# A change to a kernel

A Trainium2 kernel in Tile. Each change is traced through the code before it is run; then its result is given, and at the end why.

## The inputs

From the reference program:

~~~python
D_MODEL = 1024
BATCH = 1
SEQ = 256
DEPTH = 1
CHUNK = 64
N_META = 16
Q_BLOCK = 128
HEAD_DIM = 64
N_HEADS_FOX = 8
N_HEADS_SB = 8
WIDTH_FOX = N_HEADS_FOX * HEAD_DIM
WIDTH_SB = N_HEADS_SB * HEAD_DIM
D_FF = 2816
CONV_WIDTH = 3
EPS = 1e-6
SPLIT_SIZES = (WIDTH_FOX, WIDTH_FOX, WIDTH_FOX, N_HEADS_FOX,
               WIDTH_SB, WIDTH_SB, WIDTH_SB, D_MODEL, D_MODEL)
PROJ_WIDTH = sum(SPLIT_SIZES)
SPLIT_POINTS = tuple(sum(SPLIT_SIZES[:i + 1]) for i in range(len(SPLIT_SIZES) - 1))
PLE_DIM = 256
N_DIFF_HEADS = 8
DIFF_HEAD_DIM = 64
DIFF_V_DIM = 2 * DIFF_HEAD_DIM
N_RET_HEADS = 4
RET_KEY_DIM = 128
RET_VAL_DIM = 2 * RET_KEY_DIM
D_FF_2 = 4 * D_MODEL
RET_CHUNK = 128
DIFF_QK_W = N_DIFF_HEADS * 2 * DIFF_HEAD_DIM
DIFF_V_W = N_DIFF_HEADS * DIFF_V_DIM
RET_QK_W = N_RET_HEADS * RET_KEY_DIM
RET_V_W = N_RET_HEADS * RET_VAL_DIM
D_IN = sum(IN_SPLITS)
_drawn_inputs = setup_inputs
def setup_inputs(seed=0):
    out = dict(first_inputs(seed))
    for name, value in second_inputs(seed + 1).items():
        if name != "x":
            out[name + "_2"] = value
    return out
def setup_inputs(seed=0):
    import zlib
    import numpy as np
    out = dict(_drawn_inputs(seed))
    spreads = {}
    factors = {'conv_b': 3.039,
     'g_mix_2': 5.298,
     'lam_q1_2': 200.0,
     'lam_k1_2': 5.993,
     'lam_q2_2': 40.84,
     'lam_k2_2': 23.877,
     'g_diff_sub_2': 190.3,
     'g_ret_sub_2': 37.996,
     'g_mlp_2': 13.837,
     'g_ple_2': 200.0,
     'w_ple_gate_2': 31.568,
     'p_2': 8.0,
     'w_ple_2': 8.0}
    for name, (base, spread) in spreads.items():
        noise = np.random.default_rng([zlib.crc32(name.encode()), seed]).standard_normal(out[name].shape)
        drawn = base * np.exp(spread * noise) if base else spread * noise
        out[name] = __import__('jax').numpy.asarray(drawn.astype(out[name].dtype))
    for name, factor in factors.items():
        out[name] = (out[name] * factor).astype(out[name].dtype)
    return out
~~~

## The kernel

This version passes the check below. Parts that the changes do not touch are left out, as marked.

~~~python
from contextlib import ExitStack
import numpy as np
import concourse.bass as bass
import concourse.bass_isa as bass_isa
import concourse.tile as tile
from concourse import mybir
from concourse._compat import with_exitstack
F32 = mybir.dt.float32
F32R = mybir.dt.float32r
BF16 = mybir.dt.bfloat16
AF = mybir.ActivationFunctionType
ALU = mybir.AluOpType
AX = mybir.AxisListType
PSUM = bass.MemoryType.PSUM
P = 128
D = 1024
KD = D // P
L1 = 272
T0 = 14
NQ = L1 - T0
N2 = 256
FF1 = 2816
KF1 = FF1 // P
DOWN = ((0, 6), (6, 8), (14, 8))
FF2 = 4096
KF2 = FF2 // P
EPS = 1e-6
NEG = -1.0e30
BIG = 2.0 ** 120
LAM_INIT = 0.2
SLAB = 8 * 264
SIGMOID = "sigmoid_and_others"
EXP_LN = "natural_log_exp_and_others"
AHEAD = 2
RAW = 5
WARM = 10
TOK1 = ((0, 128), (128, 128), (256, 16))
TOKQ = ((0, 86), (86, 86), (172, 86))
TOK2 = ((0, 128), (128, 128))
def f32(ap):
    return ap.bitcast(F32)
class Weights:
    def __init__(self, nc, raw, hi, lo, plan):
        self.nc, self.rawp, self.hip, self.lop = nc, raw, hi, lo
        self.plan = plan
        self.raw, self.parts = {}, {}
        self.loaded = 0
        self.units = 0
        self.todo = []
        self.at = 0
    def load(self, upto):
        while self.loaded < min(upto, 2 * len(self.plan)):
            i, half = divmod(self.loaded, 2)
            src, nk, ncol = self.plan[i]
            k0, k1 = (nk // 2, nk) if half else (0, nk // 2)
            t = self.rawp.tile([P, SLAB // 2], F32, tag="raw", name="raw")
            v = t[:, :(k1 - k0) * ncol].rearrange("p (k c) -> p k c", k=k1 - k0)
            self.nc.sync.dma_start(v, src[k0 * P:k1 * P, :].rearrange("(k p) c -> p k c", p=P))
            self.raw[self.loaded] = t
            self.loaded += 1
    def split_unit(self):
# ... lines 62 to 64 left out
        _, nk, ncol = self.plan[i]
        if half == 0:
            self.parts[i] = (self.hip.tile([P, SLAB], F32R, tag="whi", name="whi"),
                             self.lop.tile([P, SLAB], F32R, tag="wlo", name="wlo"))
# ... lines 69 to 71 left out
        a, b = k0 * ncol, k1 * ncol
        w = self.raw.pop(self.units)[:, :b - a]
        self.nc.scalar.activation(hi[:, a:b], w, AF.Copy)
        self.todo.append((lo[:, a:b], w, hi[:, a:b]))
        self.units += 1
    def finish(self):
        for lo, w, hi in self.todo:
            self.nc.vector.tensor_tensor(lo, w, f32(hi), ALU.subtract)
        self.todo = []
        self.load(self.units + RAW)
    def start(self, n=None):
        lead = self.units - 2 * self.at
        for _ in range(min(2 * AHEAD - lead, n or (2 if lead < 2 else 1))):
            self.split_unit()
    def pump(self, n=None):
        self.start(n)
        self.finish()
    def next(self):
        i = self.at
        while self.units < 2 * (i + 1):
            self.split_unit()
            self.finish()
        self.at = i + 1
        _, nk, ncol = self.plan[i]
        hi, lo = self.parts.pop(i)
        return (hi[:, :nk * ncol].rearrange("p (k c) -> p k c", k=nk),
                lo[:, :nk * ncol].rearrange("p (k c) -> p k c", k=nk))
class Side:
    def __init__(self):
        self.evacs, self.first = [], []
        self.active, self.queue = [], []
        self.clock = 0
        self.due = 0
    def add(self, gen, gap=2.0):
        self.queue.append((gen, gap))
    @staticmethod
    def step(gens):
        keep = []
        for g in gens:
            try:
                next(g)
                keep.append(g)
            except StopIteration:
                pass
        return keep
    def evac(self):
        self.first = self.step(self.first)
        keep = []
        for stage, g in sorted(self.evacs, key=lambda e: e[0]):
            if self.step([g]):
                keep.append((stage + 1, g))
        self.evacs = keep
    def tick(self):
        self.clock += 1
        self.active = self.step(self.active)
        if self.queue and self.clock >= self.due:
            g, gap = self.queue.pop(0)
            self.due = max(self.due + gap, self.clock + gap - 0.75)
            self.active += self.step([g])
    def flush(self):
        while self.evacs:
            self.evac()
    def drain(self):
        while self.queue or self.active:
            self.tick()
# ... lines 137 to 141 left out
):
    nc = tc.nc
    ctx.enter_context(tc.manual_schedule())
    cp = ctx.enter_context(tc.tile_pool(name="const", bufs=1))
    up = ctx.enter_context(tc.tile_pool(name="act", bufs=1))
    rawp = ctx.enter_context(tc.tile_pool(name="rawp", bufs=RAW))
    hip = ctx.enter_context(tc.tile_pool(name="hip", bufs=3))
    lop = ctx.enter_context(tc.tile_pool(name="lop", bufs=3))
    tp = ctx.enter_context(tc.tile_pool(name="tmp", bufs=2))
    sp = ctx.enter_context(tc.tile_pool(name="small", bufs=2))
    mmp = ctx.enter_context(tc.tile_pool(name="mm", bufs=4, space=PSUM))
    atp = ctx.enter_context(tc.tile_pool(name="at", bufs=4, space=PSUM))
    V, A, T, G = nc.vector, nc.scalar, nc.tensor, nc.gpsimd
    w_in, w_in_2 = w_in[0], w_in_2[0]
    plan = []
    def cols(w, c0, n, k0=0, nk=KD):
        plan.append((w[k0 * P:(k0 + nk) * P, c0:c0 + n], nk, n))
    def all_cols(w, c0, width, step=256, nk=KD):
        for c in range(c0, c0 + width, step):
            cols(w, c, step, 0, nk)
# ... lines 162 to 176 left out
        for k, nk in DOWN:
# ... lines 178 to 190 left out
    all_cols(w_ple_gate[0], 0, D)
    ws = Weights(nc, rawp, hip, lop, plan)
    side = Side()
    def unit(tag, dtype=F32, shape=(P, KD, N2)):
        return up.tile(list(shape), dtype, tag=tag, name=tag)
    tab = cp.tile([P, 256], F32, name="tab")
    ident, ntri = tab[:, 0:128], tab[:, 128:256]
    misc = unit("ple", shape=(P, 2048))
    grow = misc[:, 0:512].rearrange("p (a c) -> p a c", a=4)
    gc = cp.tile([P, 256], F32, name="gc")
# ... lines 201 to 209 left out
    A.dma_start(htok2[0:16, :], x0[240:256, :])
    ws.load(1)
    nc.sync.dma_start(htok[16:128, 0, half:], x0[0:112, half:])
    A.dma_start(htok[:, 1, half:], x0[112:240, half:])
    ws.load(RAW)
    A.preload_act_table_set(EXP_LN)
    for r0, ap in ((0, g_mix[0]), (8, g_diff[0]), (9, g_ret[0].rearrange("h (a p) -> (h a p)", p=P)),
# ... lines 217 to 225 left out
    dist = cp.tile([P, 384], F32, name="dist")
    G.dma_start(dist, table[:, 1092:1476])
    bf = cp.tile([8, 1], F32, name="bf")
    G.dma_start(bf, b_forget.rearrange("a h -> h a"))
    lamv = cp.tile([1, 4, 64], F32, name="lamv")
    for i, ap in enumerate((lam_q1, lam_q2, lam_k1, lam_k2)):
        G.dma_start(lamv[:, i, :], ap)
    ones = cp.tile([P, P], F32, name="ones")
    nones = cp.tile([P, P], F32, name="nones")
    trir = cp.tile([P, P], F32R, name="trir")
    ss0 = cp.tile([P, 3], F32, name="ss0")
    epsc = cp.tile([P, 1], F32, name="epsc")
    ccol = cp.tile([P, 3, 8], F32, name="ccol")
    identb = cp.tile([P, P], BF16, name="identb")
    maskb = cp.tile([P, 2, 418], BF16, name="maskb")
# ... lines 241 to 247 left out
    def bank(pool, tag):
        return pool.tile([P, 512], F32, tag=tag, name=tag)
    def at():
        return bank(atp, "at")
    def mm():
        return bank(mmp, "mm")
    def mul(o, a, b):
        V.tensor_tensor(o, a, b, ALU.mult)
    def add(o, a, b):
        V.tensor_tensor(o, a, b, ALU.add)
    def stt(o, a, s, b, op0=ALU.mult, op1=ALU.mult):
        V.scalar_tensor_tensor(out=o, in0=a, scalar=s, in1=b, op0=op0, op1=op1)
    def split(hi, lo, src):
        A.activation(hi, src, AF.Copy)
        V.tensor_tensor(lo, src, f32(hi), ALU.subtract)
    def split_gain(hi, lo, src, g):
        A.activation(hi, src, AF.Identity, scale=g)
        stt(lo, src, g, f32(hi), ALU.mult, ALU.subtract)
    def mm3(ps, sh, sl, mh, ml, first, last, part=None):
        if part != 1:
            T.matmul(ps, sh, mh, start=first, stop=False)
            T.matmul(ps, sl, mh, start=False, stop=False)
        if part != 0:
            T.matmul(ps, sh, ml, start=False, stop=last)
    def feat_tile(ps, W, c, m, X, k, kx, s0, n, first, last, part=None):
        mm3(ps[:m, :n], W[0][:, k, c:c + m], W[1][:, k, c:c + m],
            X[0](kx)[:, s0:s0 + n], X[1](kx)[:, s0:s0 + n], first, last, part)
    def token_tile(ps, X, W, kx, k, t, first, last, part=None):
        ts = slice(t * P, (t + 1) * P)
        hi, lo = X[0](kx)[:, ts], X[1](kx)[:, ts]
        if part != 1:
            T.matmul(ps[:, 0:256], hi, W[0][:, k, :], start=first, stop=False)
            T.matmul(ps[:, 0:256], hi, W[1][:, k, :], start=False, stop=False)
        if part != 0:
            T.matmul(ps[:, 0:256], lo, W[0][:, k, :], start=False, stop=last)
    def chunks(hi, lo):
        return (lambda k: hi[:, k, :]), (lambda k: lo[:, k, :])
    def rstd_narrow(ss, rows, c, invn, cap=False):
        y0 = sp.tile([P, 16], F32, tag="ny", name="ny")[:rows, :c]
        t = sp.tile([P, 16], F32, tag="nt", name="nt")[:rows, :c]
        y = sp.tile([P, 16], F32, tag="nr", name="nr")[:rows, :c]
        hv = sp.tile([P, 16], F32, tag="nh", name="nh")[:rows, :c]
        if cap:
            v = sp.tile([P, 16], F32, tag="nv", name="nv")[:rows, :c]
            keep = sp.tile([P, 16], F32, tag="nk", name="nk")[:rows, :c]
# ... lines 293 to 295 left out
            low = sp.tile([P, 16], F32, tag="nl", name="nl")[:rows, :c]
# ... lines 297 to 299 left out
            A.activation(y0, v, AF.Ln)
            V.tensor_scalar(out=hv, in0=v, scalar1=-0.5, scalar2=None, op0=ALU.mult)
        else:
            A.activation(y0, ss, AF.Ln, bias=epsc[:rows, 0:1], scale=invn)
            V.tensor_scalar(out=hv, in0=ss, scalar1=-0.5 * invn, scalar2=-0.5 * EPS, op0=ALU.mult,
                            op1=ALU.add)
        A.activation(y0, y0, AF.Exp, scale=-0.5)
        if c <= 3:
            for i in range(c):
                stt(t[:, i:i + 1], y0[:, i:i + 1], y0[:, i:i + 1], hv[:, i:i + 1])
        else:
            mul(t, y0, y0)
            mul(t, t, hv)
        stt(y, t, 1.5, y0, ALU.add, ALU.mult)
        if cap:
            mul(y, y, keep)
        return y
    class Sums:
        def __init__(self, toks, count=KD, new=None, acc=False, early=False, mixed=False):
            self.toks, self.left, self.ps, self.new = toks, count, None, new or at
            self.acc, self.early, self.mixed, self.held = acc, early, mixed, None
        def tile(self, n):
            if self.acc and self.held is None:
                self.held = tp_tile("acc", n)
                return self.held
            return tp_tile("sq", n)
        def columns(self, sq):
            first = self.ps is None
            if first:
                self.ps = self.new()
            for i, (t0, n) in enumerate(self.toks):
                T.matmul(self.ps[:n, i:i + 1], sq[:, t0:t0 + n], ones[:, 0:1],
                         start=first and i == 0, stop=self.left == 0, skip_group_check=True)
        def add(self, sq):
            self.left -= 1
            if self.acc and self.left:
                if sq is not self.held:
                    eng = G if self.mixed and self.left % 2 else V
                    eng.tensor_tensor(self.held, self.held, sq, ALU.add)
                if self.left == 1 and self.early:
                    self.columns(self.held)
                return
            if self.acc and not self.early:
                self.columns(self.held)
            self.columns(sq)
        def rstd(self, invn=1.0 / D):
            rows = max(n for _, n in self.toks)
            n = len(self.toks)
            return rstd_narrow(self.ps[:rows, :n], rows, n, invn)
    def bcast(ps, y, toks):
        for i, (t0, n) in enumerate(toks):
            T.matmul(ps[:, t0:t0 + n], y[0:n, i:i + 1].to_broadcast([n, P]), ident[0:n, 0:n],
                     start=True, stop=True)
    def tp_tile(tag, n):
        if tag == "acc":
            return tp.tile([P, NQ], F32, tag="acc", name="acc", bufs=2)[:, :n]
        if n <= L1:
            return tp.tile([P, L1], F32, tag="s", name=tag, bufs=8)[:, :n]
        return tp.tile([P, 418], F32, tag="b", name=tag, bufs=7)[:, :n]
    def period(gen=None, split=True):
        if split:
            ws.start()
        side.evac()
        if gen is not None:
            side.evacs.append((0, gen))
        side.tick()
        if split:
            ws.finish()
    def feat_tiles(slabs, X, s0, n):
        for _ in range(slabs):
            W = ws.next()
            for c in range(0, W[0].shape[2] - W[0].shape[2] % P, P):
                yield lambda ps, k, nk, part=None, W=W, c=c: feat_tile(
                    ps, W, c, P, X, k, k, s0, n, k == 0, k == nk - 1, part)
    def token_tiles(slabs, X):
        for _ in range(slabs):
            W = ws.next()
            for t in range(2):
                yield lambda ps, k, nk, part=None, W=W, t=t: token_tile(
                    ps, X, W, k, k, t, k == 0, k == nk - 1)
    def linear(tiles, nk, evac, wave=0, make=None, sums=None, after=None, settle=9, hold=0, pump=(2, 4)):
        j = 0
        if wave:
            for _ in range(settle):
                if side.evacs:
                    side.evac()
            got = [next(tiles) for _ in range(wave)]
            pss = [mm() for _ in got]
            sqs = []
            for k in range(nk):
                if make is not None:
                    sqs.append(make(k))
                for part in ((0, 1) if make is not None else (None,)):
                    for ps, f in zip(pss, got):
                        f(ps, k, nk, part)
                if sums is not None and k:
                    sums.add(sqs[k - 1])
                if make is None and k in pump:
                    ws.pump(1)
                if k == nk - 2:
                    side.flush()
            if sums is not None:
                sums.add(sqs[nk - 1])
            if after is not None:
                side.first = side.step([after])
            for ps in pss:
                side.evacs.append((0, evac(ps, j)))
                side.tick()
                j += 1
            if after is None:
                side.evac()
                ws.pump()
        for f in tiles:
            ps = mm()
            for k in range(nk):
                f(ps, k, nk)
                if k == 4 and side.first:
                    side.first = side.step(side.first)
            period(evac(ps, j), j + 1 != hold)
            j += 1
    def deep(groups, kall, X, n, evac, hold=False):
        side.flush()
        for g in range(groups):
            pss = [mm(), mm()]
            for k0 in range(0, kall, 8):
                W = ws.next()
                nk = min(8, kall - k0)
                for t in range(2):
                    for k in range(nk):
                        feat_tile(pss[t], W, t * P, P, X, k, k0 + k, 0, n,
                                  k0 + k == 0, k0 + k == kall - 1)
                    last = k0 + nk == kall
                    period(evac(pss[t], 2 * g + t) if last else None,
                           not hold or not last or 2 * g + t + 1 < 2 * groups)
    R = cp.tile([P, KD, NQ], F32, name="R")
    xh = unit("xh", F32R, (P, KD, L1))
    xl = unit("xl", F32R, (P, KD, L1))
    X1 = chunks(xh, xl)
    zb = cp.tile([P, 512], BF16, name="zb")
    V.memset(zb, 0.0)
    ps = mm()
    for _ in range(WARM):
        T.matmul(ps, zb[:, 0:P], zb, start=True, stop=True)
# ... lines 443 to 450 left out
    def head_transpose(k):
        ps = at()
        ks = slice(k * P, (k + 1) * P)
        T.transpose(ps[:, 0:128], htok[:, 0, ks], ident)
        T.transpose(ps[:, 128:256], htok[:, 1, ks], ident)
        T.transpose(ps[:, 256:272], htok2[0:16, ks], ident[0:16, 0:16])
        return ps
    heads = {}
    junk = unit("u3", shape=(P, 2, D))
    def sumsq(o, src, acc):
        V.tensor_tensor_reduce(out=o, in0=src, in1=src, op0=ALU.mult, op1=ALU.add, scale=1.0,
                               scalar=0.0, accum_out=acc)
    sumsq(junk[0:16, 1], htok2[0:16, :], ss0[0:16, 2:3])
    def head_high(k):
        A.activation(xh[:, k, :], heads[k][:, 0:L1], AF.Identity, scale=gc[:, k:k + 1])
    def head_make(k):
# ... lines 467 to 474 left out
        stt(xl[:, k, :], heads[k][:, 0:L1], gc[:, k:k + 1], f32(xh[:, k, :]), ALU.mult, ALU.subtract)
        A.activation(R[:, k, :], heads.pop(k)[:, T0:L1], AF.Copy)
        if k in (0, 4, 6):
            ws.split_unit()
        if k == 7:
            sumsq(junk[:, 1], htok[:, 1, :], ss0[:, 1:2])
            A.activation(junk[:, 0], htok[:, 0, :], AF.Square, accum_out=ss0[:, 0:1])
        if k in (1, 5, 7):
            ws.finish()
    rb = up.tile([P, L1], F32, tag="rbA", name="rb")
    rb8 = up.tile([P, NQ], F32, tag="rbB", name="rb8")
    def first_stats():
        y = rstd_narrow(ss0, P, 3, 1.0 / D)
        yield
        ps = at()
        bcast(ps, y, TOK1)
        A.activation(rb, ps[:, :L1], AF.Copy)
        A.activation(rb8, ps[:, T0:L1], AF.Copy, scale=0.125)
    def set_up():
        A.activation(maskb.rearrange("p a c -> p (a c)"), mask32, AF.Copy)
        A.activation(identb, ident, AF.Copy)
        A.activation(trir, ntri, AF.Copy)
        ps = at()
        T.transpose(ps[:, 32:73], grow[0:41, 1, :], ident[0:41, 0:41])
        T.transpose(ps[:, 73:161], grow[0:88, 2, :], ident[0:88, 0:88])
        T.transpose(ps[:, 161:249], grow[0:88, 3, :], ident[0:88, 0:88])
        A.activation(gc[:, 32:249], ps[:, 32:249], AF.Copy)
        V.tensor_scalar(out=gc[:, 40:41], in0=gc[:, 40:41], scalar1=1.0 - LAM_INIT, scalar2=None,
                        op0=ALU.mult)
        yield
    nlam = cp.tile([P, 1], F32, name="nlam")
    def lam_task():
        t = sp.tile([1, 2, 64], F32, tag="lt", name="lt")
        s = sp.tile([1, 4], F32, tag="ls", name="ls")
        mul(t, lamv[:, 0:2, :], lamv[:, 2:4, :])
        V.tensor_reduce(out=s[:, 0:2], in_=t, axis=AX.X, op=ALU.add)
        A.activation(s[:, 0:2], s[:, 0:2], AF.Exp)
        V.tensor_tensor(s[:, 2:3], s[:, 1:2], s[:, 0:1], ALU.subtract)
        V.tensor_scalar(out=s[:, 3:4], in0=s[:, 2:3], scalar1=-LAM_INIT, scalar2=None, op0=ALU.add)
        yield
        ps = at()
        T.matmul(ps[:, 0:1], ones[0:1, :], s[0:1, 3:4], start=True, stop=True)
        V.tensor_copy(nlam, ps[:, 0:1])
    G_MIX, G_DIFF, G_RET, G_MLP, G_PLE, G_FIN = 32, 40, 41, 49, 57, 65
    CW, CB = (73, 117, 161), 205
    def g1(i):
        return gc[:, i:i + 1]
# ... lines 522 to 527 left out
    def ev_v(ps, c, fox):
        vf = tp_tile("vf", L1)
        mul(vf, ps[:, :L1], rb)
        yield
# ... lines 532 to 537 left out
        if fox:
# ... lines 539 to 541 left out
            A.activation(vext2[:, 2 * c + 1, 64:128], pt[0:16, 320:384], AF.Copy)
        else:
            A.activation(vb[:, :, c * P:(c + 1) * P], v, AF.Copy)
            A.activation(vb2[:, c * P:(c + 1) * P], pt[0:16, 256:384], AF.Copy)
    def ev_f(ps):
        nx = tp_tile("fn", L1)[0:8]
        t = tp_tile("ft", L1)[0:8]
        mul(nx, ps[0:8, :L1], rb[0:8, :])
        V.tensor_scalar(out=nx, in0=nx, scalar1=-1.0, scalar2=bf, op0=ALU.mult, op1=ALU.subtract)
        A.activation(t, nx, AF.Abs)
        A.activation(t, t, AF.Exp, scale=-1.0)
        A.activation(t, t, AF.Ln, bias=1.0)
        yield
        stt(nx, nx, 0.0, t, ALU.max, ALU.add)
        V.tensor_tensor_scan(out=t, data0=nx, data1=nx, initial=0.0, op0=ALU.add, op1=ALU.bypass)
# ... lines 557 to 563 left out
    def ev_k(k):
        def go(ps, c):
            mul(k[:, c, :], ps[:, :L1], rb)
            yield
        return go
    def ev_q(q, task, gap):
        def go(ps, c):
            mul(q[:, c, :], ps[:, :NQ], rb8)
            side.add(task(c), gap)
            yield
        return go
    ROWS = (slice(0, 64), slice(64, 128))
    def scores(S, m, k, q, c):
        for i in range(2):
            T.matmul(S[i][:, 0:418], identb, maskb[:, m, :], start=True, stop=False,
                     skip_group_check=True)
        for o, kk, qq in ((slice(0, 258), slice(0, 128), slice(0, 258)),
                          (slice(258, 402), slice(128, 256), slice(114, 258)),
                          (slice(402, 418), slice(256, 272), slice(242, 258))):
            for i, r in enumerate(ROWS):
                T.matmul(S[i][0:kk.stop - kk.start, o], k[r, c, kk], q[r, c, qq], start=False,
                         stop=kk.stop == 272, skip_group_check=True)
    def fox(c):
        heads = (2 * c, 2 * c + 1)
        S = [at(), at()]
        scores(S, 0, ka, qa, c)
        yield
        mx = []
        for i, h in enumerate(heads):
            m = tp_tile("m", NQ)
            V.tensor_scalar(out=m, in0=S[i][:, 0:258], scalar1=ccol[:, 0, h:h + 1], scalar2=None,
                            op0=ALU.add)
            stt(m[:, 114:258], S[i][:, 258:402], ccol[:, 1, h:h + 1], m[:, 114:258], ALU.add, ALU.max)
            stt(m[:, 242:258], S[i][:, 402:418], ccol[:, 2, h:h + 1], m[:, 242:258], ALU.add, ALU.max)
            mx.append(tp_tile("mx", NQ))
            G.partition_all_reduce(mx[i], m, P, bass_isa.ReduceOp.max)
        yield
        yield
        es = []
        for i, h in enumerate(heads):
            e = tp_tile("e", 418)
            for k, (o, n) in enumerate(((0, 258), (258, 144), (402, 16))):
                stt(e[:, o:o + n], S[i][:, o:o + n], ccol[:, k, h:h + 1], mx[i][:, 258 - n:258],
                    ALU.add, ALU.subtract)
            A.activation(e, e, AF.Exp)
            es.append(e)
        yield
        ps = [at(), at()]
        for i, h in enumerate(heads):
            e = es[i]
            T.matmul(ps[i][:, 0:258], vext[:, 0, h, :], e[:, 0:258], start=True, stop=False,
# ... lines 615 to 619 left out
        yield
        po, pd = tp_tile("po", NQ), tp_tile("pd", NQ)
        for i, r in enumerate(ROWS):
            A.activation(po[r], ps[i][r, :NQ], AF.Copy)
            A.activation(pd[r], ps[i][ROWS[1 - i], :NQ], AF.Copy)
# ... lines 625 to 628 left out
    def sbk(c):
        S = [at(), at()]
# ... lines 631 to 633 left out
        for s in S:
            a = tp_tile("e", 418)
            A.activation(a, s[:, 0:418], AF.Abs)
            A.activation(a, a, AF.Exp, scale=-1.0)
            A.activation(a, a, AF.Ln, bias=1.0)
            stt(a, s[:, 0:418], 0.0, a, ALU.max, ALU.add)
            ah, al = [tp.tile([P, 418], F32R, tag="b", name="sp", bufs=7) for _ in range(2)]
            split(ah, al, a)
            parts.append((a, ah, al))
        yield
        for s, (a, ah, al) in zip(S, parts):
# ... lines 645 to 649 left out
        yield
        es = [tp_tile("p", 418) for _ in S]
        for e, s in zip(es, S):
            A.activation(e, s[:, 0:418], AF.Exp)
        ps = at()
        for o, v, x, first in ((slice(0, 258), lambda hs: vb[:, 0, hs], lambda e: e[:, 0:258], True),
                               (slice(114, 258), lambda hs: vb[:, 1, hs], lambda e: e[:, 258:402], False),
                               (slice(242, 258), lambda hs: vb2[:, hs], lambda e: e[0:16, 402:418], False)):
            for i, r in enumerate(ROWS):
                h = 2 * c + i
                T.matmul(ps[r, o], v(slice(h * 64, h * 64 + 64)), x(es[i]), start=first,
# ... lines 661 to 663 left out
    def va_phase():
        W = None
        for i in range(2):
            units = ws.units
            W = W2 = None
            if i == 0:
                pss = [mm(), mm()]
                ws.split_unit()
                ws.finish()
                for k in range(KD):
                    head_make(k)
                    if k == 0:
                        W = ws.next()
                    for part in range(2):
                        for c in range(2):
                            feat_tile(pss[c], W, c * P, P, X1, k, k, 0, L1, k == 0, k == KD - 1,
                                      part)
                side.first = side.step([first_stats()])
                side.add(set_up())
                side.add(lam_task())
                for c in range(2):
                    side.evacs.append((0, ev_v(pss[c], c, True)))
            else:
                W = ws.next()
                for c in range(2):
                    ps = mm()
                    for k in range(KD):
                        feat_tile(ps, W, c * P, P, X1, k, k, 0, L1, k == 0, k == KD - 1)
                    period(ev_v(ps, 2 + c, True))
        ps = mm()
        for k in range(KD):
            feat_tile(ps, W, 256, 8, X1, k, k, 0, L1, k == 0, k == KD - 1)
        period(ev_f(ps))
    def at_offset(evac, j0):
        return lambda ps, j: evac(ps, j + j0)
    va_phase()
    Oh = unit("u2", F32R, (P, KD, NQ))
    Ol = unit("u3", F32R, (P, KD, NQ))
    for i in (0, 2):
        linear(feat_tiles(1, X1, 0, L1), KD, at_offset(ev_k(ka), i))
        linear(feat_tiles(1, X1, T0, NQ), KD, at_offset(ev_q(qa, fox, 4.0), i))
    linear(feat_tiles(2, X1, 0, L1), KD, ev_k(kb))
    linear(feat_tiles(2, X1, T0, NQ), KD, ev_q(qb, sbk, 3.0))
    linear(feat_tiles(2, X1, 0, L1), KD, lambda ps, c: ev_v(ps, c, False))
    ga = unit("u0", shape=(P, KD, NQ))
    gb = unit("u1", shape=(P, KD, NQ))
    def ev_gate(ps, j):
        mul((ga if j < 8 else gb)[:, j % 8, :], ps[:, :NQ], rbq)
        yield
    linear(feat_tiles(8, X1, T0, NQ), KD, ev_gate)
    side.flush()
    side.drain()
    def sigmoids():
        A.preload_act_table_set(SIGMOID)
        for g in (ga, gb):
            for k in range(0, KD, 2):
                A.activation(g[:, k:k + 2, :], g[:, k:k + 2, :], AF.Sigmoid)
                yield
        A.preload_act_table_set(EXP_LN)
    side.active += side.step([sigmoids()])
    def ev_fox(ps, j):
        mul(ga[:, j, :], ps[:, :NQ], ga[:, j, :])
        yield
    xh = unit("xh", F32R, (P, KD, L1))
    xl = unit("xl", F32R, (P, KD, L1))
    X1 = chunks(xh, xl)
    def ev_mix(ps, j):
        t = tp_tile("t", NQ)
        mul(t, ps[:, :NQ], gb[:, j, :])
        add(t, t, ga[:, j, :])
        A.activation(xh[:, j, 0:NQ], t, AF.Copy)
        yield
        V.tensor_tensor(xl[:, j, 0:NQ], t, f32(xh[:, j, 0:NQ]), ALU.subtract)
    OB = (lambda k: Oh[:, 4 + k, :]), (lambda k: Ol[:, 4 + k, :])
    linear(feat_tiles(2, chunks(Oh, Ol), 0, NQ), 4, ev_fox)
    linear(feat_tiles(2, OB, 0, NQ), 4, ev_mix)
    ptok = unit("u4", shape=(P, 2, 256))
    G.dma_start(ptok, p_2[0, 0].rearrange("(t p) c -> p t c", p=P))
    pwr = unit("u0", shape=(P, 2, D))
    G.dma_start(pwr, w_ple[0].rearrange("(k p) c -> p k c", p=P))
    pwh, pwl = unit("u1", F32R, (P, 2, D)), unit("u2", F32R, (P, 2, D))
    pw = unit("u6", F32R, (P, 4, N2))
    ph, pl = pw[:, 0:2, :], pw[:, 2:4, :]
    raw = unit("u7", shape=(P, KD, NQ))
    def ev_raw(n, sums):
        def go(ps, j):
            sq = sums.tile(n)
            A.activation(sq, ps[:, :n], AF.Square)
            A.activation(raw[:, j, 0:n], ps[:, :n], AF.Copy)
            yield
            sums.add(sq)
        return go
    def p_prep():
        for k in range(2):
            ps = at()
            for t in range(2):
                T.transpose(ps[:, t * P:(t + 1) * P], ptok[:, t, k * P:(k + 1) * P], ident)
            yield
            split(ph[:, k, :], pl[:, k, :], ps[:, 0:N2])
        yield
        for k in range(2):
            split(pwh[:, k, :], pwl[:, k, :], pwr[:, k, :])
            yield
    side.add(p_prep())
    sm = Sums(TOKQ, acc=True, early=True)
    linear(feat_tiles(4, X1, 0, NQ), KD, ev_raw(NQ, sm), wave=3, hold=KD)
    side.drain()
    ple = unit("ple", shape=(P, 2, D))
    def residual(sums, after, toks, off, n, gout, gnext, fill):
        side.evac()
        fill(0)
        side.flush()
        y = sums.rstd()
        ws.start(1)
        fill(1)
        pb = at()
        bcast(pb, y, toks)
        fill(2)
        hi = unit("xh", F32R, (P, KD, L1))
        lo = unit("xl", F32R, (P, KD, L1))
        sqs = {}
        def res(k):
            return R[:, k, off:off + n]
        def normed(k, eng):
            t = tp_tile("t", n)
            stt(t, raw[:, k, 0:n], g1(gout + k), pb[:, :n])
            eng.tensor_tensor(res(k), res(k), t, ALU.add)
        def high(k):
            A.activation(hi[:, k, 0:n], res(k), AF.Identity, scale=g1(gnext + k))
            sqs[k] = after.tile(n)
            A.activation(sqs[k], res(k), AF.Square)
        def make(k):
            if k == 0:
                normed(0, V)
                normed(1, G)
                high(0)
            if k + 2 < KD:
                normed(k + 2, G)
            if k + 1 < KD:
                high(k + 1)
            stt(lo[:, k, 0:n], res(k), g1(gnext + k), f32(hi[:, k, 0:n]), ALU.mult, ALU.subtract)
            if k in (4, 6):
                ws.start(1)
            if k in (1, 5, 7):
                ws.finish()
            if k in (0, 1, 5, 6):
                fill(3)
            return sqs[k]
        return chunks(hi, lo), make
    def next_rstd(sums, n, dst, box, table=None):
        y = box["y"] = sums.rstd()
        if table is not None:
            A.preload_act_table_set(table)
        yield
        ps = at()
        bcast(ps, y, sums.toks)
        for d, s in dst:
            A.activation(d, ps[:, :n], AF.Copy, scale=s)
    def ple_filler(W, stages):
        held = []
        def fill(stage):
            if stage == 3:
                dst, src = held.pop(0)
                A.activation(dst, src, AF.Copy)
                return
            for t, c in stages[stage]:
                ps = at() if len(held) < 3 else mm()
                ts, cs = slice(t * P, (t + 1) * P), slice(c, c + 512)
                for k in range(2):
                    mm3(ps, ph[:, k, ts], pl[:, k, ts], W[0][:, k, cs], W[1][:, k, cs], k == 0, k == 1)
                held.append((ple[:, t, cs], ps))
        return fill
    box = {}
    s1 = Sums(TOKQ, acc=True, mixed=True)
    X2, make = residual(sm, s1, TOKQ, 0, NQ, 8, 16, ple_filler(
        (pwh, pwl), ([(0, 0)], [(0, 512)], [(1, 0), (1, 512)])))
    fh = [unit(f"u{i}", F32R) for i in range(3)]
    fl = [unit(f"u{i + 3}", F32R) for i in range(3)]
    rb2 = up.tile([P, NQ], F32, tag="rbC", name="rb2")
    conv = {}
    def ev_conv(ps, j):
        g, i = divmod(j, 2)
        val = g % 2
        f = 2 * (g // 2) + i
        ch = f + KF1 * val
        ur = tp_tile("ur", NQ)
        mul(ur, ps[:, :NQ], rb2)
        t = tp.tile([P, 418], F32, tag="b", name="cv", bufs=7)[:, :N2]
        A.activation(t, ur[:, 2:258], AF.Identity, bias=g1(CB + ch), scale=g1(CW[2] + ch))
        yield
        stt(t, ur[:, 1:257], g1(CW[1] + ch), t, ALU.mult, ALU.add)
        stt(t, ur[:, 0:256], g1(CW[0] + ch), t, ALU.mult, ALU.add)
        if not val:
            A.activation(t, t, AF.Gelu_apprx_tanh)
            conv[f] = t
            return
        yield
        mul(t, t, conv.pop(f))
        A.activation(fh[f // 8][:, f % 8, :], t, AF.Copy)
        yield
        V.tensor_tensor(fl[f // 8][:, f % 8, :], t, f32(fh[f // 8][:, f % 8, :]), ALU.subtract)
    linear(feat_tiles(KF1, X2, 0, NQ), KD, ev_conv, wave=3, make=make, sums=s1,
           after=next_rstd(s1, NQ, [(rb2, 1.0)], box))
    rawt = unit("u7", shape=(P, 2, D))
    ssf = cp.tile([P, 8], F32, name="ssf")
    FX = (lambda k: fh[k // 8][:, k % 8, :]), (lambda k: fl[k // 8][:, k % 8, :])
    def ev_down(ps, c, t):
        A.activation(rawt[:, t, c * 256:(c + 1) * 256], ps[:, 0:256], AF.Copy)
        A.activation(tp_tile("sq", N2), ps[:, 0:256], AF.Square,
                     accum_out=ssf[:, 4 * t + c:4 * t + c + 1])
        yield
    def down_rstd(t):
        ss = sp.tile([P, 1], F32, tag="sf", name="sf")
        V.tensor_reduce(out=ss, in_=ssf[:, 4 * t:4 * t + 4], axis=AX.X, op=ALU.add)
        return rstd_narrow(ss, P, 1, 1.0 / D)
    def down_scale(t, y):
        for i in range(4):
            seg = rawt[:, t, i * 256:(i + 1) * 256]
            if i % 2:
                A.activation(seg, seg, AF.Copy, scale=y)
            else:
                V.tensor_scalar(out=seg, in0=seg, scalar1=y, scalar2=None, op0=ALU.mult)
    side.flush()
    A.preload_act_table_set(EXP_LN)
    for c in range(4):
        pss = [mm(), mm()]
        for k0, nk in DOWN:
            W = ws.next()
            last = k0 + nk == KF1
            if c == 3 and last:
                ws.start(2)
                ws.finish()
            for t in range(2):
                for k in range(nk):
                    token_tile(pss[t], FX, W, k0 + k, k, t, k0 + k == 0, k0 + k == KF1 - 1)
                if c < 3 or not last:
                    period(ev_down(pss[t], c, t) if last else None)
                    continue
                side.flush()
                next(ev_down(pss[t], c, t))
                if t == 0:
                    down_scale(0, down_rstd(0))
# ... lines 906 to 908 left out
    va = unit("u2", shape=(P, 2, D))
    sqs = unit("u3", shape=(P, 2, KD, P))
    r3 = cp.tile([P, 2], F32, name="r3")
    turned = {}
    def turn_raw(t, i):
        turned[t, i] = at()
        for k in range(4):
            c = (4 * i + k) * P
            T.transpose(turned[t, i][:, k * P:(k + 1) * P], rawt[:, t, c:c + P], ident)
    def res(k, t):
        return R[:, k, 2 + t * P:2 + (t + 1) * P]
    def normed(k, t):
        stt(res(k, t), turned[t, k // 4][:, (k % 4) * P:(k % 4 + 1) * P], g1(24 + k), res(k, t),
            ALU.mult, ALU.add)
    def high(k, t):
        A.activation(hi[:, k, t * P:(t + 1) * P], res(k, t), AF.Identity, scale=g1(G_MIX + k))
    def low(k, t):
        ts = slice(t * P, (t + 1) * P)
        stt(lo[:, k, ts], res(k, t), g1(G_MIX + k), f32(hi[:, k, ts]), ALU.mult, ALU.subtract)
    def squares(t, i):
        A.activation(sqs[:, t, 4 * i:4 * i + 4, :],
                     R[:, 4 * i:4 * i + 4, 2 + t * P:2 + (t + 1) * P], AF.Square)
    def mix_sums(t):
        ps = turned[t] = at()
        for i in range(KD):
            T.matmul(ps[:, 0:1], sqs[:, t, i, :], ones[:, 0:1], start=i == 0, stop=i == KD - 1)
    def mix_rstd(t):
        V.tensor_copy(r3[:, t:t + 1], rstd_narrow(turned[t][:, 0:1], P, 1, 1.0 / D))
    def ev_va(ps, c, t):
        A.activation(va[:, t, c * 256:(c + 1) * 256], ps[:, 0:256], AF.Identity, scale=r3[:, t:t + 1])
        yield
    W = [ws.next(), ws.next()]
    wave = [[mm(), mm()], [mm(), mm()]]
    turn_raw(0, 0)
    turn_raw(0, 1)
    y = None
    for t in range(2):
# ... lines 946 to 948 left out
        for k in range(KD):
# ... lines 950 to 956 left out
            if t == 0:
                if k == 1:
                    y = down_rstd(1)
                if k == 2:
                    down_scale(1, y)
            elif k in (2, 5):
                ws.start(1)
            elif k in (4, 7):
                ws.finish()
            for part in range(2):
                for c in range(2):
                    token_tile(wave[t][c], X3, W[c], k, k, t, k == 0, k == KD - 1, part)
            if t == 0 and k in (4, 5):
                turn_raw(1, k - 4)
            if t == 1 and k == 0:
                mix_sums(0)
            if t == 1 and k == 3:
                mix_rstd(0)
            if t == 1 and k == 5:
                next(ev_va(wave[0][0], 0, 0))
                next(ev_va(wave[0][1], 1, 0))
    Rx = R[:, :, 2:258]
    rb3 = up.tile([P, N2], F32, tag="rbA", name="rb3")
    rbn = up.tile([P, N2], F32, tag="rbB", name="rbn")
    rbk = up.tile([P, N2], F32, tag="rbC", name="rbk")
# ... lines 982 to 987 left out
    ya = None
    def ev_to(dst, scale, j0=0, task=None):
        def go(ps, j):
            mul(dst[:, j0 + j, :], ps[:, :N2], scale)
            if task is not None:
                side.add(task(j0 + j), 3.0)
            yield
        return go
    def ev_tokens(dst):
        def go(ps, j):
            c, t = divmod(j, 2)
            A.activation(dst[:, t, c * 256:(c + 1) * 256], ps[:, 0:256], AF.Identity,
                         scale=r3[:, t:t + 1])
            yield
        return go
    ssd = cp.tile([P, 16], F32, name="ssd")
    ssr = cp.tile([P, 8], F32, name="ssr")
    def diff(h):
        al = tp_tile("al", 384)
        A.activation(al, dist, AF.Copy, scale=float(2.0 ** -(h + 1)))
        S = [at(), at()]
# ... lines 1009 to 1012 left out
        yield
        nl = [tp_tile("nl", 384), tp_tile("nl", 384)]
        st = sp.tile([P, 8], F32, tag="st", name="st")
        for c in range(2):
            for t, (a, b) in enumerate(((0, 128), (128, 384))):
                i = 2 * c + t
                V.tensor_tensor_reduce(out=nl[c][:, a:b], in0=S[c][:, a:b], in1=al[:, a:b],
# ... lines 1020 to 1024 left out
        rs = sp.tile([P, 4], F32, tag="rs", name="rs")
        V.reciprocal(rs, st[:, 4:8])
        V.tensor_scalar(out=rs[:, 2:4], in0=rs[:, 2:4], scalar1=nlam, scalar2=None, op0=ALU.mult)
        for t, (a, b) in enumerate(((0, 128), (128, 384))):
            V.tensor_scalar(out=nl[1][:, a:b], in0=nl[1][:, a:b], scalar1=rs[:, 2 + t:3 + t],
                            scalar2=None, op0=ALU.mult)
# ... lines 1031 to 1034 left out
        yield
        aT = tp_tile("aT", 384)
        A.activation(aT, pt[:, 0:384], AF.Copy)
        ps = at()
# ... lines 1039 to 1043 left out
        A.activation(ya[:, :, hs], ps[:, 0:256].rearrange("p (t c) -> p t c", t=2), AF.Copy)
        sq = tp_tile("sq", N2)
        V.tensor_scalar(out=sq, in0=ps[:, 0:256], scalar1=-2.0 ** 64, scalar2=2.0 ** 64, op0=ALU.max,
                        op1=ALU.min)
        yield
        for t in range(2):
            cs = slice(t * P, (t + 1) * P)
            A.activation(sq[:, cs], sq[:, cs], AF.Square, scale=2.0 ** -4,
                         accum_out=ssd[:, 2 * h + t:2 * h + t + 1])
    def scaled(y, r):
        for t in range(2):
            V.tensor_scalar(out=y[:, t, :], in0=y[:, t, :], scalar1=r[:, t:t + 1], scalar2=None,
                            op0=ALU.mult)
    def diff_norm():
        y = rstd_narrow(ssd, P, 16, 2.0, cap=True)
        yield
        ps = {}
        for i in range(10):
# ... lines 1062 to 1067 left out
            if i > 1:
                h = i - 2
                split_gain(yah[:, h, :], yal[:, h, :], ps.pop(i - 1)[:, 0:N2], g1(G_DIFF))
            yield
    def ret_norm():
        for _ in range(3):
# ... lines 1074 to 1076 left out
        for k in range(KD):
            t = tp_tile("t", N2)
            A.activation(t, gr[:, k, :], AF.Sigmoid)
            mul(gr[:, k, :], gr[:, k, :], t)
# ... lines 1081 to 1083 left out
        ps = {}
        for i in range(6):
# ... lines 1086 to 1093 left out
            if i > 1:
                src = ps.pop(i - 1)
                for e in range(2):
                    k = 2 * i - 4 + e
                    t = tp_tile("t", N2)
                    stt(t, src[:, e * N2:(e + 1) * N2], g1(G_RET + k), gr[:, k, :])
                    split(yrh[:, k, :], yrl[:, k, :], t)
            yield
    def ret(h):
        dec = tp_tile("dec", 384)
        G.dma_start(dec, table[:, 1476 + 384 * h:1860 + 384 * h])
        S = at()
        T.matmul(S[:, 0:256], kr[:, h, 0:128], qr[:, h, :], start=True, stop=True)
        T.matmul(S[:, 256:384], kr[:, h, 128:256], qr[:, h, 128:256], start=True, stop=True)
        yield
        s = tp_tile("e", 418)[:, :384]
        mul(s, S[:, 0:384], dec)
        yield
        ps = at()
# ... lines 1113 to 1118 left out
        for t in range(2):
            A.activation(tp_tile("sq", N2), ps[:, t * N2:(t + 1) * N2], AF.Square,
                         accum_out=ssr[:, 2 * h + t:2 * h + t + 1])
        yield
    def mix_rows():
        ps = at()
        bcast(ps, r3, TOK2)
        for dst, scale in ((rbn, -0.125), (rb3, 1.0), (rbk, 128.0 ** -0.5)):
            A.activation(dst, ps[:, :N2], AF.Copy, scale=scale)
        yield
    W = None
    for j in range(4):
        c, t = divmod(j + 4, 2)
        W = W if t else ws.next()
        ps = mm()
# ... lines 1134 to 1171 left out
    def ev_brd(ps, j):
        mul(gate_a[:, j, :], ps[:, :N2], gate_a[:, j, :])
        yield
# ... lines 1175 to 1180 left out
    def ev_brr(ps, j):
        t = tp_tile("t", NQ)[:, :N2]
        mul(t, ps[:, :N2], gate_r[:, j, :])
        add(t, t, gate_a[:, j, :])
        A.activation(mh[:, j, 0:N2], t, AF.Copy)
        yield
        V.tensor_tensor(ml[:, j, 0:N2], t, f32(mh[:, j, 0:N2]), ALU.subtract)
# ... lines 1188 to 1191 left out
    def ev_x(hi, lo, scale, gain, sums, turn=None):
        def go(ps, j):
# ... lines 1194 to 1201 left out
            sq = sums.tile(N2)
# ... lines 1203 to 1210 left out
    linear(feat_tiles(4, chunks(mh, ml), 0, N2), KD, ev_x(xh, xl, None, G_MLP, s2), wave=3)
    gh = [unit(f"u{i}", F32R) for i in (0, 1, 2, 4)]
    gl = [unit(f"u{i}", F32R) for i in (6, 7)]
    rbs = up.tile([P, N2], F32, tag="rbA", name="rbs")
    def ev_ff1(ps, j):
        t = tp_tile("t", NQ)[:, :N2]
        A.activation(t, ps[:, :N2], AF.Relu)
        hi, lo = gh[j // 8][:, j % 8, :], gl[j // 8][:, j % 8, :]
        mul(t, t, t)
        A.activation(hi, t, AF.Copy)
        yield
        V.tensor_tensor(lo, t, f32(hi), ALU.subtract)
    side.evac()
    gl += [unit(t, F32R, (P, KD, L1))[:, :, 0:N2] for t in ("xh", "xl")]
    linear(feat_tiles(16, chunks(xh, xl), 0, N2), KD, ev_ff1, wave=3, settle=0)
    side.flush()
    def square_rb():
        yield from next_rstd(s2, N2, [(rbs, 1.0)], box)
        mul(rbs, rbs, rbs)
# ... lines 1230 to 1233 left out
    def turn(j, r):
        if j == 0:
            ob.extend([at() for _ in range(4)])
        for t in range(2):
            T.transpose(ob[2 * t + j // 4][:, (j % 4) * P:(j % 4 + 1) * P], r[:, t * P:(t + 1) * P],
                        ident)
# ... lines 1240 to 1246 left out
    ssp = cp.tile([P, 8], F32, name="ssp")
    def gate_rstd():
        box["y"] = s3.rstd()
        A.preload_act_table_set(SIGMOID)
        yield
    def ev_ple_gate(ps, j):
        c, t = divmod(j, 2)
        cs = slice(c * 256, (c + 1) * 256)
# ... lines 1255 to 1262 left out
        sq = tp_tile("sq", N2)
# ... lines 1264 to 1268 left out
    linear(token_tiles(4, chunks(xh2, xl2)), KD, ev_ple_gate, wave=3, settle=0, after=gate_rstd())
    for _, gen in side.evacs:
        for _ in gen:
            pass
    ss = sp.tile([P, 2], F32, tag="sf", name="sf")
    V.tensor_reduce(out=ss, in_=ssp.rearrange("p (t c) -> p t c", t=2), axis=AX.X, op=ALU.add)
    y = rstd_narrow(ss, P, 2, 1.0 / D)
    for i in range(4):
        t, cs = i // 2, slice((i % 2) * 512, (i % 2 + 1) * 512)
# ... lines 1278 to 1299 left out
_INS = ['x', 'meta_tokens', 'norm_gains', 'w_in', 'b_forget', 'w_o_fox', 'w_o_sb', 'w_out', 'w_up',
# ... lines 1301 to 1303 left out
_OUTS = [((1, 256, 1024), 'float32')]
def kernel(**inputs):
# ... lines 1306 to 1312 left out
    for name in _INS:
        a = np.ascontiguousarray(inputs[name])
        arrays[f"in_{name}_dram"] = a
        args.append(nc.dram_tensor(f"in_{name}_dram", a.shape, _mybir.dt.from_np(a.dtype), kind="ExternalInput").ap())
    for i, (shape, dtype) in enumerate(_OUTS):
        dt = _mybir.dt.from_np(np.dtype(dtype))
        args.append(nc.dram_tensor(f"out_{i}_dram", shape, dt, kind="ExternalOutput").ap())
# ... lines 1320 to 1324 left out
~~~

## The check

Each version is built for the chip and then run in the instruction-level simulator with its race detector on. The run must end, and the outputs must be finite and agree with the reference within bounds. A version can fail by a data race, a semaphore race, a deadlock, NaN or inf, wrong values, a read of memory that it has not written, or a refusal by the build. The simulator fills memory that was never written with NaN and refuses most reads of bytes that still belong to an earlier tile. Tile gives a tile its slot at its first write; tiles of one tag take their slots in the order in which the code first writes them, while other ready work may be reordered; a deadlock over slots is found when the kernel is built.

## Change 1, to the kernel above

~~~diff
--- before.py
+++ after.py
@@ -333,9 +333,10 @@
         def add(self, sq):
             self.left -= 1
             if self.acc and self.left:
-                if sq is not self.held:
-                    eng = G if self.mixed and self.left % 2 else V
-                    eng.tensor_tensor(self.held, self.held, sq, ALU.add)
+                if self.mixed and self.left % 2 == 0:
+                    self.columns(sq)
+                elif sq is not self.held:
+                    add(self.held, self.held, sq)
                 if self.left == 1 and self.early:
                     self.columns(self.held)
                 return
@@ -377,7 +378,7 @@
             for t in range(2):
                 yield lambda ps, k, nk, part=None, W=W, t=t: token_tile(
                     ps, X, W, k, k, t, k == 0, k == nk - 1)
-    def linear(tiles, nk, evac, wave=0, make=None, sums=None, after=None, settle=9, hold=0, pump=(2, 4)):
+    def linear(tiles, nk, evac, wave=0, make=None, sums=None, after=None, settle=9, hold=0, pump=(2, 4), late=0):
         j = 0
         if wave:
             for _ in range(settle):
@@ -402,6 +403,7 @@
                 sums.add(sqs[nk - 1])
             if after is not None:
                 side.first = side.step([after])
+            ws.pump(late) if late else None
             for ps in pss:
                 side.evacs.append((0, evac(ps, j)))
                 side.tick()
@@ -766,19 +768,18 @@
             yield
     side.add(p_prep())
     sm = Sums(TOKQ, acc=True, early=True)
-    linear(feat_tiles(4, X1, 0, NQ), KD, ev_raw(NQ, sm), wave=3, hold=KD)
+    linear(feat_tiles(4, X1, 0, NQ), KD, ev_raw(NQ, sm), wave=3)
     side.drain()
     ple = unit("ple", shape=(P, 2, D))
     def residual(sums, after, toks, off, n, gout, gnext, fill):
         side.evac()
-        fill(0)
+        fill(2)
         side.flush()
         y = sums.rstd()
-        ws.start(1)
-        fill(1)
+        fill(6)
         pb = at()
         bcast(pb, y, toks)
-        fill(2)
+        fill(7)
         hi = unit("xh", F32R, (P, KD, L1))
         lo = unit("xl", F32R, (P, KD, L1))
         sqs = {}
@@ -790,7 +791,7 @@
             eng.tensor_tensor(res(k), res(k), t, ALU.add)
         def high(k):
             A.activation(hi[:, k, 0:n], res(k), AF.Identity, scale=g1(gnext + k))
-            sqs[k] = after.tile(n)
+            sqs[k] = after.tile(n) if k % 2 == 0 else tp_tile("sq", n)
             A.activation(sqs[k], res(k), AF.Square)
         def make(k):
             if k == 0:
@@ -802,12 +803,12 @@
             if k + 1 < KD:
                 high(k + 1)
             stt(lo[:, k, 0:n], res(k), g1(gnext + k), f32(hi[:, k, 0:n]), ALU.mult, ALU.subtract)
-            if k in (4, 6):
+            if k == 4:
                 ws.start(1)
-            if k in (1, 5, 7):
+            if k == 6:
                 ws.finish()
-            if k in (0, 1, 5, 6):
-                fill(3)
+            if k:
+                fill(2 if k < 3 else 1)
             return sqs[k]
         return chunks(hi, lo), make
     def next_rstd(sums, n, dst, box, table=None):
@@ -819,24 +820,24 @@
         bcast(ps, y, sums.toks)
         for d, s in dst:
             A.activation(d, ps[:, :n], AF.Copy, scale=s)
-    def ple_filler(W, stages):
-        held = []
-        def fill(stage):
-            if stage == 3:
-                dst, src = held.pop(0)
-                A.activation(dst, src, AF.Copy)
-                return
-            for t, c in stages[stage]:
-                ps = at() if len(held) < 3 else mm()
+    def ple_products():
+        for t in range(2):
+            for c in (0, 512):
+                ps = at()
                 ts, cs = slice(t * P, (t + 1) * P), slice(c, c + 512)
                 for k in range(2):
-                    mm3(ps, ph[:, k, ts], pl[:, k, ts], W[0][:, k, cs], W[1][:, k, cs], k == 0, k == 1)
-                held.append((ple[:, t, cs], ps))
-        return fill
+                    for i, (a, b) in enumerate(((ph, pwh), (pl, pwh), (ph, pwl))):
+                        T.matmul(ps, a[:, k, ts], b[:, k, cs], start=k == 0 and i == 0,
+                                 stop=k == 1 and i == 2)
+                        yield
+                A.activation(ple[:, t, cs], ps, AF.Copy)
+    products = ple_products()
+    def fill(n):
+        for _ in range(n):
+            next(products, None)
     box = {}
     s1 = Sums(TOKQ, acc=True, mixed=True)
-    X2, make = residual(sm, s1, TOKQ, 0, NQ, 8, 16, ple_filler(
-        (pwh, pwl), ([(0, 0)], [(0, 512)], [(1, 0), (1, 512)])))
+    X2, make = residual(sm, s1, TOKQ, 0, NQ, 8, 16, fill)
     fh = [unit(f"u{i}", F32R) for i in range(3)]
     fl = [unit(f"u{i + 3}", F32R) for i in range(3)]
     rb2 = up.tile([P, NQ], F32, tag="rbC", name="rb2")
@@ -863,7 +864,7 @@
         yield
         V.tensor_tensor(fl[f // 8][:, f % 8, :], t, f32(fh[f // 8][:, f % 8, :]), ALU.subtract)
     linear(feat_tiles(KF1, X2, 0, NQ), KD, ev_conv, wave=3, make=make, sums=s1,
-           after=next_rstd(s1, NQ, [(rb2, 1.0)], box))
+           after=next_rstd(s1, NQ, [(rb2, 1.0)], box), late=1)
     rawt = unit("u7", shape=(P, 2, D))
     ssf = cp.tile([P, 8], F32, name="ssf")
     FX = (lambda k: fh[k // 8][:, k % 8, :]), (lambda k: fl[k // 8][:, k % 8, :])
~~~

### Trace

**Step 1. The hunks, in order.**
- `Sums.add`: with `mixed` and an even `left`, the square goes to `self.columns(sq)` (PE, an `at` bank). Otherwise `add(self.held, ...)` runs on VectorE. The GpSimd add is gone.
- `linear`: new argument `late`, and `ws.pump(late)` after `side.first` is stepped. It touches tags `raw`, `whi`, `wlo`.
- The `ev_raw` linear loses `hold=KD`, so its last period also splits a weight unit.
- `residual`: stages 0, 1, 2 become `fill(2)`, `fill(6)`, `fill(7)`, and `ws.start(1)` goes.
- `high`: `after.tile(n)` only for even k, else `tp_tile("sq", n)`.
- `make`: start at k 4, finish at k 6, and `fill(2 if k < 3 else 1)` for k ≥ 1.
- `ple_filler` becomes generator `ple_products` (`at` banks, `ph`, `pl`, `pwh`, `pwl`, `ple`), advanced by `fill(n)`.
- The conv linear gets `late=1`.

**Step 2. `Sums.add` by hand.** Does `add` inside the method mean the method itself? A method body does not see class scope, so it resolves to the enclosing `def add(o, a, b)`, a VectorE add.

For `s1`, `left` starts at 8:
- sqs[0] gives 7: it is `held`, nothing is issued.
- sqs[1] gives 6: `columns`, a new bank, start on i = 0.
- sqs[2] gives 5: added into `held`.
- sqs[3] gives 4: columns. sqs[4] gives 3: add. sqs[5] gives 2: columns. sqs[6] gives 1: add, and `early` is false.
- sqs[7] gives 0: `columns(held)`, then `columns(sq)`.

Each square is counted once. For `sm`, `mixed` is false, so all middle adds stay on VectorE and `early` sends `held` at `left == 1`.

**Step 3. The accumulation bits of the `s1` bank.** `start=first and i == 0` clears the bank once. Columns 1 and 2 then find clear bits and overwrite, and later calls accumulate. The Trainium skill's PSUM page states that a `first_mm` matmul clears the whole bank over the quadrants it writes. All three token groups have 86 rows, hence the same three quadrants, and the columns are disjoint. Wave matmuls of other groups go to other tiles, hence other banks. `skip_group_check=True` covers the repeated stop. This is sound.

**Step 4. `high` and the square tiles.** At k = 0 `after.tile` makes `held` (tag `acc`). At even k later it returns `tp_tile("sq", n)`, the same as the odd branch. The tag and the number of `s` tiles do not change. The PE now reads odd squares, but `columns(sqs[k-1])` is issued right after wave k, so each slot comes free as the loop proceeds.

**Step 5. `at` banks.** Four slots. At `fill(2)` the `sm` bank and the first product bank are live. `rstd` reads the `sm` bank. Then come product 1, `pb` and product 2. In the wave, `pb` (last read by `normed(7)` in `make(5)`), the `s1` bank and one or two product banks are live: at most four. Each product's evacuation is issued before the next `at()`, so no cycle appears.

**Step 6. Weight units.** The wave calls `next` for two slabs. `make(4)` splits one unit of the third slab, `make(6)` finishes it, and `pump(1)` does its second half. That is three slabs in three `whi` slots. Later splits need a slab whose matmuls are already issued. `start` caps the lead at `2 * AHEAD`, also in the period without `hold`. The inside of `split_unit` is partly left out, but its calls keep order.

**Step 7. Operands of the products.** `p_prep` has finished at `side.drain()`, so `ph`, `pl`, `pwh`, `pwl` are written. `fh[1]` and `fh[2]` share tags u1 and u2, but their first writes are in `ev_conv` for f ≥ 8, after all product matmuls in code order. Operands are F32R, as in `mm3`. Nothing fails here.

**Step 8. Does the generator finish?** The body has 2 × 2 × 2 × 3 = 24 matmuls, with a `yield` after each. The line `A.activation(ple[:, t, cs], ps, AF.Copy)` comes after the sixth yield of a bank, so it is run by the next call that follows. Numbering the `next` calls:
- `fill(2)`: 1–2, bank (0,0), matmuls 1 and 2.
- `fill(6)`: 3–8. Calls 3–6 complete bank (0,0). Call 7 evacuates it and starts (0,512). Call 8 is its second matmul.
- `fill(7)`: 9–15. Calls 9–12 complete (0,512). Call 13 evacuates it and starts (1,0). Calls 14 and 15 are matmuls 2 and 3.
- `make(0)`: none, since `if k:` is false.
- `make(1)`: 16–17. `make(2)`: 18–19. Call 18 completes (1,0). Call 19 evacuates it and starts (1,512).
- `make(3)` to `make(7)`: calls 20–24. Call 24 issues the sixth matmul of (1,512) and stops at its yield.

The total is 2 + 6 + 7 + 4 + 5 = 24 calls. The last evacuation, `ple[:, 1, 512:1024]`, needs call 25.

**Step 9. Does another line make call 25?** `linear` calls `make(k)` once per k in `range(nk)`, nk = 8. `residual` is invoked once in the printed code. `products` and this `fill` are names new with the change, and every added line is in the diff. No added line advances the generator after the wave, so the copy is not emitted. The replaced code popped four held pairs (`fill(3)` at k 0, 1, 5, 6) and so wrote all four pieces.

**Step 10. Who reads the missing piece?** `ple` is `unit("ple", shape=(P, 2, D))`, sharing tag `ple` (one slot) with `misc`. The new tile owns the slot after its first write, but columns 512–1023 of t = 1 get none. The consumer sits in lines left out (`ev_ple_gate` is partly left out). Its printed loop covers c = 0..3 for both t, which takes in t = 1, columns 512–1023. Those bytes are then unwritten by this tile and hold what `misc` left or the NaN fill.

**Step 11. Weighing.** The changed sums, banks and weight splitting hold. The missing evacuation follows from program text and occurs on every schedule. The forecast is that the first read of `ple[:, 1, 512:]` meets bytes never written under that tile. Less likely, it shows as NaN or wrong numbers. The one uncertainty is that the reading line is not printed.

Verdict before the run: it reads memory that it has not written, or goes out of bounds (chance of passing: 4 in 100).

### Result

The version read memory that it had not written, or went out of bounds.

~~~text
RuntimeError: Attempt to read data for sbuf tensor ple_2626 (id: 267) accessed memory that's uninitialized
~~~

## Trying a fix

Steps 8 to 10 found this fault: the refused read of `ple_2626` is of the tile `ple`, whose last quarter, `ple[:, 1, 512:1024]`, needs call 25 while the schedule makes 24. The repair can supply one more call; `make` can give it inside the wave.

~~~diff
--- before.py
+++ after.py
@@ -809,5 +809,5 @@
                 ws.finish()
             if k:
-                fill(2 if k < 3 else 1)
+                fill(2 if k < 4 else 1)
             return sqs[k]
         return chunks(hi, lo), make
~~~

`make` now advances the generator 2 + 2 + 2 + 1 + 1 + 1 + 1 = 10 times, so with 2 + 6 + 7 the total is 25. Call 24 falls in `make(6)`, and call 25 in `make(7)` issues the last copy and ends the generator, which `next(products, None)` accepts. The fourth product bank is still taken in `make(2)`, so the order of `at` slots is unchanged. A hidden second fault in the later, partly unprinted code is the remaining risk. Chance of passing: 92 in 100.

The patched version passed the check.

The pass confirms that the one missing call was the fault; the patched version was not run on a chip. The patch cures it: the last copy is now emitted, in `make(7)`. No part of the change is given up; matmuls 21 to 24 are each issued one `make` earlier. Raising `fill(7)` to `fill(8)` would also supply the call, untested. The change's other hunks were not tested one by one.

## Why change 1 failed

The rule is from the code: a statement that follows a generator's last reached `yield` does not run until `next` is called again. Before the change, `fill(3)` popped a held pair and copied a whole bank at once, and its four calls wrote all four pieces. A chip would be harmed too (not run), since the copy is absent from the program and stale bytes would take the product's place.

The trace in hindsight. One sentence is false. Step 5 says that each product's evacuation is issued before the next `at()`. `pb = at()` comes while the copy of bank (0,512) is still waiting for call 13, the `s1` bank is taken while (1,512) is open, and in the failing version the copy of (1,512) is never issued, as step 8 finds. Only the first three copies come before the next product's `at()`. The four slots still suffice, so the verdict did not rest on it. Steps 8 and 9 decided it, and they hold on a recount.

Step 10 rested on left-out lines for the read itself, and step 6 partly on `split_unit`. The message shows a refused read of a `ple` tile but not which columns; that the one added call made the version pass bears out the piece that step 10 named. The patched version's pass also supports the conclusions of steps 2 to 7 in the simulator, apart from that sentence, since it keeps those hunks.

To carry over. When straight-line code is turned into a generator advanced a fixed number of times, count the `next` calls against the yields plus any statement after the last yield: with N yields, that tail needs call N + 1.
